# Two conditioned transformer layers with convolution, latent attention and squared-ReLU MLPs

A Trainium2 kernel in raw Bass, and a series of changes to it. Each change is traced through the code, then its result is given.

The kernel runs two layers over 1024 sample and 128 prompt tokens, a gated convolution in layer 0 and latent attention in layer 1, each followed by a squared-ReLU MLP of eight chunks. SP streams weight blocks into two slots, ACT rounds each into `w_hi`, Pool subtracts to get `w_lo`, and PE forms each product with these blocks as three float32r matmuls. PE fills numbered stages that alternate between PSUM banks 0–2 and 3–5 and raises `stage_done`; ACT or DVE empties a stage and raises `stage_free`. In an MLP chunk four up blocks yield `hid_hi` from ACT and `hid_lo` from DVE, and four down blocks of two stages each read them behind `hid_lo_done`. DVE computes modulation columns between these steps with `mod_next`, and `Place` turns program positions into semaphore counts inside the loops.

## The inputs

The reference program's inputs, by name, type and shape:

~~~text
x_prompt: float32 [1, 128, 1024]
x_sample: float32 [1, 1024, 1024]
cache_ckv: float32 [1, 1, 128, 256]
cache_kpe: float32 [1, 1, 128, 32]
c: float32 [1, 1024]
c_ctx: float32 [1024]
norm1_g: float32 [2, 1024]
norm2_g: float32 [2, 1024]
mod_w: float32 [2, 1024, 6144]
mod_b: float32 [2, 6144]
mlp_w1: float32 [2, 1024, 4096]
mlp_w2: float32 [2, 4096, 1024]
sc_w_in: float32 [1, 1024, 3072]
sc_conv_w: float32 [1, 3, 1024]
sc_conv_b: float32 [1, 1024]
sc_w_out: float32 [1, 1024, 1024]
mla_w_dq: float32 [1, 1024, 384]
mla_q_norm_g: float32 [1, 384]
mla_w_uq: float32 [1, 384, 1536]
mla_w_dkv: float32 [1, 1024, 288]
mla_kv_norm_g: float32 [1, 256]
mla_w_ukv: float32 [1, 256, 2048]
mla_qn_g: float32 [1, 96]
mla_kn_g: float32 [1, 96]
mla_w_o: float32 [1, 1024, 1024]
hy_w_in: float32 [0, 1024, 3072]
hy_conv_w: float32 [0, 3, 3072]
hy_conv_b: float32 [0, 3072]
hy_f_w0: float32 [0, 33, 64]
hy_f_b0: float32 [0, 64]
hy_f_w1: float32 [0, 64, 64]
hy_f_b1: float32 [0, 64]
hy_f_w2: float32 [0, 64, 64]
hy_f_b2: float32 [0, 64]
hy_f_w3: float32 [0, 64, 2048]
hy_sin_freq: float32 [0, 64]
hy_bias: float32 [0, 1024]
hy_w_out: float32 [0, 1024, 1024]
~~~

## The kernel

This version passes the check below. Parts that the changes do not touch are left out, as marked.

~~~python
from contextlib import ExitStack
import concourse.bass as bass
from concourse import mybir
from concourse.alu_op_type import AluOpType as ALU
ACT = mybir.ActivationFunctionType
AX_X = mybir.AxisListType.X
F32 = mybir.dt.float32
F32R = mybir.dt.float32r
ds = bass.ds
P = 128
D = 1024
KT = D // P
NS, NP = 1024, 128
N = NS + NP
NT = N // P
TB = 384
BANK = 512
FF = 4 * D
HT = 4
CHUNKS = FF // (HT * P)
MODS = 6 * KT
FIRST_MODS = 2 * KT
LATER_MODS = 2 * MODS - FIRST_MODS
EPS = 1e-6
HEADS, NOPE, ROPE, QK, VD = 16, 64, 32, 96, 64
QR, KVR = 384, 256
QT, CT = QR // P, KVR // P
KEYS = N + 128
KTILES = KEYS // P
PROMPT_K, CACHE_K = 8, 9
PAIRS = HEADS // 2
AUG = NT
QROWS = QK + AUG
SCALE = float(QK) ** -0.5
WSLOT = 1024
LAYERS = 2
STEPS = 19
STEP = [(k, q * 512, 512, q) for q in range(2) for k in (0, 1, 2, 3, 4, 5, 6, 7, CACHE_K)] + [(PROMPT_K, NS, NP, 2)]
PR = 3
LAG = 3
SPLIT_AT = 4
TURN_A = STEPS + 1
MAX_B, MAX_A = 0, TURN_A + 2
ROWS_B, ROWS_A = MAX_B + 13, MAX_A + 13
MLP_MODS = (0, 2, 3, 4, 5, 6)
SKEW = 2
BLOCKS_IN, BLOCKS_OUT, BLOCKS_CHUNK = 3 * KT, KT, 2 * HT
MLP_BLOCKS = CHUNKS * BLOCKS_CHUNK
B_IN = 0
B_OUT = B_IN + BLOCKS_IN
B_MLP0 = B_OUT + BLOCKS_OUT
B_LAT = B_MLP0 + MLP_BLOCKS
B_ATT = B_LAT + QT + CT + 1
B_WO = B_ATT + 2 * PAIRS
B_MLP1 = B_WO + BLOCKS_OUT
B_END = B_MLP1 + MLP_BLOCKS
VEC = {}
_row = 0
for _name, _rows in (("norm1_g", 2 * KT), ("norm2_g", 2 * KT), ("conv_w", 3 * KT), ("conv_b", KT),
                     ("c", KT), ("c_ctx", KT), ("q_norm_g", QT), ("kv_norm_g", CT)):
    VEC[_name] = (_row, _row + _rows)
    _row += _rows
VROWS = _row
def block_words(b):
    if B_ATT <= b < B_WO:
        return QT * 2 * QK + CT * 2 * NOPE if (b - B_ATT) % 2 == 0 else CT * 2 * VD
    return WSLOT
def raw_loaded(b):
    return 16 * (b // 2 + 1)
def block_stages(b):
    if B_ATT <= b < B_WO:
        return 0
    for start in (B_MLP0, B_MLP1):
        if start <= b < start + MLP_BLOCKS:
            return 1 if (b - start) % BLOCKS_CHUNK < HT else 2
    return 1
NORM_STAGES = {B_IN: 1, B_MLP0: 1, B_LAT: 1, B_LAT + QT + 1: 1, B_ATT: 1, B_MLP1: 1}
def stages_through(b):
    return sum(block_stages(k) for k in range(0, b + 1)) + sum(n for k, n in NORM_STAGES.items() if k <= b)
STAGES = 2 + stages_through(B_END - 1)
U_V, U_TURN, U_QK, U_MAX = 3, 6, 8, 1
U_PAIR = U_V + U_TURN + U_QK + U_MAX + U_TURN + U_MAX
U_LEAD = U_QK + U_TURN + U_MAX
def attention_released(b):
    p, odd = divmod(b - B_ATT, 2)
    if odd:
        return U_LEAD + p * U_PAIR + U_V
    return U_QK if p == 0 else U_LEAD + (p - 1) * U_PAIR + U_V + U_TURN + U_QK
class Place:
    def __init__(self, **at):
        self.at, self.step, self.i = dict(at), {}, None
    def enter(self, i, **step):
        self.i, self.step, self.entered = i, step, dict(self.at)
    def leave(self, turns):
# ... lines 95 to 99 left out
        self.i, self.step = None, {}
    def count(self, key, back=0, f=lambda n: n):
        n = self.at[key] - back
        v = f(n)
        if self.i is None or not self.step.get(key):
            return v
        return self.i * (f(n + self.step[key]) - v) + v
def build(nc, T, outs):
    y_t, new_ckv, new_kpe = outs
    with ExitStack() as ctx:
        def sem(name):
            return ctx.enter_context(nc.semaphore(name))
        cursor = [(nc.sbuf_base + 31) // 32 * 32]
        def at(name, shape, dt, offset):
            return nc.alloc_sbuf_tensor_at(name, shape, dt, offset=offset)
        def new(name, shape, dt=F32):
            words = 1
            for n in shape[1:]:
                words *= n
            t = at(name, shape, dt, cursor[0])
            cursor[0] += (words * 4 + 31) // 32 * 32
            return t
        ident = new("ident", [P, P])
        ones = new("ones", [P, P])
        eps = new("eps", [P, 1])
        vec = new("vec", [P, VROWS])
        mod_bias = new("mod_bias", [P, 2 * MODS])
        mod = new("mod", [P, 2 * MODS, 2])
        cond = new("cond", [P, KT, 2])
        cond_tmp = new("cond_tmp", [P, KT, 2])
        cond_row = new("cond_row", [P, 2, D])
        trig = at("trig", [P, 2, NT, ROPE], F32, cursor[0] - 2 * D * 4)
        kpe_rot = at("kpe_rot", [P, KTILES, ROPE], F32, cursor[0] - 2 * D * 4 + 2 * NT * ROPE * 4)
        sums = at("sums", [P, N], F32, cursor[0] - N * 4)
        assert 2 * D >= 2 * NT * ROPE + KTILES * ROPE + N
        mod_acc = new("mod_acc", [P, 2, 2])
        gain = new("gain", [P, 4, KT, 2])
        root = new("root", [P, NT])
        rstd = new("rstd", [P, N])
        rot_cos, rot_sin, rot_a, rot_b = (
            at(f"rot{k}", [P, NT, ROPE], F32, cursor[0] - N * 4 + k * NT * ROPE * 4) for k in range(4))
        kpe = new("kpe", [P, KTILES, ROPE])
        kpe_sq = new("kpe_sq", [P, KTILES])
        g_q = new("g_q", [P, QK])
        g_k = new("g_k", [P, QK])
        g_qk = new("g_qk", [P, NOPE])
        w_raw = [new(f"w_raw{s}", [P, WSLOT]) for s in range(2)]
        w_hi = [new(f"w_hi{s}", [P, WSLOT], F32R) for s in range(2)]
        w_lo = [new(f"w_lo{s}", [P, WSLOT], F32R) for s in range(2)]
        G0 = cursor[0]
        v32 = new("v32", [P, KT, N])
        hid_hi = at("hid_hi", [P, HT, N], F32R, G0)
        hid_lo = at("hid_lo", [P, HT, N], F32R, G0 + HT * N * 4)
        mod_first0 = at("mod_first0", [P, KT, WSLOT], F32, G0)
        ql = at("ql", [P, QT, N], F32, G0)
        ckv = at("ckv", [P, CT, KEYS], F32, G0 + QT * N * 4)
        kpe_t = at("kpe_t", [P, N], F32, G0 + QT * N * 4 + CT * KEYS * 4)
# ... lines 157 to 168 left out
        TW = N + 4
        tmp = [new(f"tmp{s}", [P, TW]) for s in range(3)]
        TOP = cursor[0]
# ... lines 172 to 191 left out
        ps = nc.alloc_psum_tensor("ps", [P, 8 * BANK], F32)
        def bank(k, n=BANK):
            return ps[:, k * BANK:k * BANK + n]
        def stage_ps(s):
            return ps[:, 3 * (s % 2) * BANK:3 * (s % 2 + 1) * BANK].rearrange("p (t n) -> p t n", t=3)[:, :, 0:TB]
        def mean_ps(s):
            b0 = (3 * (s % 2) + 2) * BANK + TB
            return ps[:, b0:b0 + NT]
        def parts(s, tile):
            v = stage_ps(s)
            return [(v[:, 0:2, :], tile[:, 0:2 * TB].rearrange("p (t n) -> p t n", t=2), 0),
                    (v[:, 2, 0:NS - 2 * TB], tile[:, 2 * TB:NS], 0),
                    (v[:, 2, NS - 2 * TB:TB], tile[:, NS:N], 1)]
        mod_prod = ps[:, 6 * BANK:8 * BANK]
        def cols3(tile):
            return tile.rearrange("p (t n) -> p t n", t=3)
        def unit_ps(k):
            return k % 3 * BANK
        def pv_ps(g, rows_, n):
            return ps[rows_, (5 + g % 3) * BANK:(5 + g % 3) * BANK + n]
        SEGS = ((0, NS, 0), (NS, N, 1))
# ... lines 213 to 265 left out
        x_dram = nc.dram_tensor("x_spill", [P, KT, N], F32, kind="Internal").ap()
# ... lines 267 to 269 left out
        def _(sp):
            L = Place(b=0, m=FIRST_MODS)
            def load(index, words=WSLOT):
                s = L.at["b"] % 2
                src = wall[ds(index, 1), :, 0:words].rearrange("a p n -> p (a n)")
# ... lines 275 to 278 left out
                L.at["b"] += 1
            def load_mod(index):
                s = L.at["m"] % 2
                src = mod_rows[ds(index, 1), :, :].rearrange("a p n -> p (a n)")
# ... lines 283 to 295 left out
            def load_in(f, m):
                for k in range(3):
                    load(f * 3 + k)
                    load_mod(m + k)
# ... lines 300 to 324 left out
            if LAYERS > 1:
# ... lines 326 to 328 left out
                sp.dma_start(trig[:, :, :, :], T["trig"]).then_inc(gains_in, 16)
                sp.wait_ge(stage_done, stages_through(B_LAT - 1))
                sp.dma_start(ckv[:, :, N:KEYS], T["cache_t"]).then_inc(cache_loaded, 16)
                for k in range(2, QT + CT + 1):
# ... lines 333 to 348 left out
            for j in range(KT):
                sp.wait_ge(stage_free, STAGES - KT + j + 1)
                sp.dma_start(y_t[:, j, :], x[:, j, :]).then_inc(y_stored, 16)
            sp.wait_ge(y_stored, 16 * KT)
        @block.gpsimd
        def _(pool):
            L = Place(b=0)
            A = Place(j=0)
            pool.memset(ones[:, 0:P // 2], 1.0).then_inc(ones_set, 1)
            pool.memset(ones[:, P // 2:P], 1.0).then_inc(stage_free, 1)
            pool.memset(eps[:, :], EPS).then_inc(stage_free, 1)
            def split_lo(words=WSLOT):
                s = L.at["b"] % 2
                pool.wait_ge(w_hi_done, L.count("b", -1))
                pool.tensor_tensor(w_lo[s][:, 0:words], w_raw[s][:, 0:words], w_hi[s][:, 0:words].bitcast(F32),
                                   ALU.subtract).then_inc(w_lo_done, 1)
                L.at["b"] += 1
            def split_pairs(n):
                with pool.Fori(0, n) as i:
                    L.enter(i, b=2)
                    split_lo()
                    split_lo()
                    L.leave(n)
# ... lines 372 to 413 left out
        def _(act):
            L = Place(b=0, s=2, hid=0, acc=0)
            C = dict(rms=0, t=0)
            A = Place(j=0, u=0, r=0, p=0)
            def split_hi(words=WSLOT):
                b = L.at["b"]
                s = b % 2
                act.wait_ge(w_loaded[s], L.count("b", 0, raw_loaded))
                if B_ATT <= b - 2 < B_WO:
                    act.wait_ge(unit_done, L.count("b", 2, attention_released))
                elif L.i is not None or b >= 2:
                    act.wait_ge(stage_done, L.count("b", 2, stages_through))
                act.activation(w_hi[s][:, 0:words], w_raw[s][:, 0:words], ACT.Copy).then_inc(w_hi_done, 1)
                L.at["b"] += 1
            def square(src, t, width):
                if L.i is not None or L.at["acc"] >= 2:
                    act.wait_ge(acc_done, L.count("acc", 1))
                act.activation(tmp[t][:, 0:N], src, ACT.Square, scale=width ** -0.5).then_inc(sq_done, 1)
                L.at["acc"] += 1
            def rms(src, n, width):
                for j in range(n):
                    square(src(j), j % 2, width)
                C["rms"] += 1
                act.wait_ge(mean_mm, C["rms"])
                act.activation(root[:, :], mean_ps(L.at["s"]), ACT.Sqrt, bias=eps[:, 0:1]).then_inc(mean_root, 1)
                act.wait_ge(stage_done, L.at["s"] - 1)
                act.activation(cols3(rstd[:, :]), stage_ps(L.at["s"]), ACT.Copy).then_inc(stage_free, 1)
                L.at["s"] += 1
            def norm(layer, which, sums=True):
                if sums:
                    rms(None, 0, D)
                shift = layer * MODS + 3 * which * KT
                for j in range(KT):
                    act.wait_ge(t_done, C["t"] + 1)
                    for a, z, c in SEGS:
                        ins = act.activation(h_hi[:, j, a:z], tmp[j % 2][:, a:z], ACT.Identity,
                                             bias=mod[:, shift + j, c:c + 1])
                    ins.then_inc(h_hi_done, 1)
                    C["t"] += 1
            def split_rows(src):
                for j in range(KT):
                    act.activation(h_hi[:, j, :], src[:, j, :], ACT.Copy).then_inc(h_hi_done, 1)
            def stream_square(j, t):
                act.wait_ge(stage_free, L.count("s"))
                square(x[:, ds(j, 1), :].rearrange("p a n -> p (a n)"), t, D)
            def out_blocks():
                with act.Fori(0, KT // 2) as i:
# ... lines 461 to 466 left out
            def chunk(split_last=True, squares=False):
                for k in range(2 * HT):
                    if k < HT:
                        act.wait_ge(stage_done, L.count("s", 1))
                        act.activation(cols3(tmp[0][:, 0:N]), stage_ps(L.at["s"]), ACT.Relu).then_inc(relu_done, 1)
                        L.at["s"] += 1
                        act.wait_ge(stage_free, L.count("s"))
                        act.activation(hid_hi[:, k, :], tmp[1][:, 0:N], ACT.Copy).then_inc(hid_hi_done, 1)
                        L.at["hid"] += 1
                    else:
                        for half in range(2):
                            L.at["s"] += 1
                            if squares:
                                stream_square(2 * (k - HT) + half, half)
                    if split_last or k < 2 * HT - 2:
                        split_hi()
            def mlp(layer):
                with act.Fori(0, CHUNKS - 1) as c:
                    L.enter(c, b=2 * HT, s=3 * HT, hid=HT)
                    chunk()
                    L.leave(CHUNKS - 1)
                last = layer == LAYERS - 1
                chunk(not last, not last)
            act.wait_ge(vec_loaded, 16)
            for k, name in enumerate(("c", "c_ctx")):
                a, z = VEC[name]
                ins = act.activation(cond_tmp[:, :, k], vec[:, a:z], ACT.Exp, scale=-1.0)
            ins.then_inc(cond_act, 1)
            act.wait_ge(row_mm, 1)
            act.activation(cond_row[:, :, :].rearrange("p c n -> p (c n)"), ps[:, 0:2 * D], ACT.Copy).then_inc(row_out, 1)
            def x_tile(j):
                act.wait_ge(x_loaded[j], 16)
                return x[:, j, :]
            rms(x_tile, KT, D)
            split_hi()
            split_hi()
            norm(0, 0, False)
            def in_blocks():
                for k in range(6):
                    if k % 3 == 0:
                        act.wait_ge(stage_done, L.count("s", 1))
                        act.wait_ge(stage_free, L.count("s"))
                        act.activation(cols3(tmp[0][:, 0:N]), stage_ps(L.at["s"]), ACT.Copy).then_inc(stage_free, 1)
                    L.at["s"] += 1
                    split_hi()
            with act.Fori(0, KT // 2) as i:
                L.enter(i, b=6, s=6)
                in_blocks()
                L.leave(KT // 2)
            act.wait_ge(stage_free, L.at["s"])
            split_rows(v32)
            out_blocks()
            norm(0, 1)
            mlp(0)
            if LAYERS > 1:
                def latent_high(hi, t, n):
                    for j in range(n):
                        act.wait_ge(t_done, C["t"] + 1)
                        act.activation(hi[:, j, :], t[:, j, :], ACT.Copy).then_inc(h_hi_done, 1)
                        C["t"] += 1
                norm(1, 0)
                for k in range(QT + CT + 1):
# ... lines 529 to 533 left out
                    if k == QT - 1:
                        act.wait_ge(stage_free, L.at["s"])
                        for j in range(QT):
                            square(ql[:, j, :], j % 2, QR)
                    if k == QT:
                        rms(None, 0, QR)
                    if k == QT + CT - 1:
                        act.wait_ge(stage_free, L.at["s"])
                        for j in range(CT):
                            square(ckv[:, j, 0:N], j % 2, KVR)
                act.wait_ge(stage_done, L.at["s"] - 2)
                latent_high(ql_hi, ql, QT)
                rms(None, 0, KVR)
# ... lines 547 to 551 left out
                def unit_high(out, in_):
                    act.wait_ge(unit_done, A.count("u", -1))
                    act.activation(out, in_, ACT.Copy).then_inc(unit_hi, 1)
                    A.at["u"] += 1
                def v_units(k):
                    for a, z in groups(KTILES, 4):
                        b0 = unit_ps(k)
                        unit_high(v_cols(v_hi, a, z), ps[:, b0:b0 + (z - a) * 2 * VD].rearrange(
                            "p (t h n) -> p t h n", h=2, n=VD))
                        k += 1
                def turn_units(k, s):
                    for dst, tiles in ((qT_hi[s], NT), (kT_hi[s], KTILES)):
                        for a, z in groups(tiles, 4):
                            b0 = unit_ps(k)
                            unit_high(dst[0:QK, a * P:z * P], ps[0:QK, b0:b0 + (z - a) * P])
                            k += 1
                def token_rstd():
                    act.wait_ge(ssq_done, A.count("r", -1))
                    act.activation(r_tok[:, :], ssq[:, :], ACT.Sqrt, bias=eps[:, 0:1]).then_inc(r_root, 1)
                    A.at["r"] += 1
                def step(head, j):
# ... lines 573 to 578 left out
                    act.wait_ge(p_exp, A.count("j", -1))
                    act.activation(p_hi[s][:, 0:n], p32[s][:, 0:n], ACT.Copy).then_inc(p_hi_done, 1)
                    A.at["j"] += 1
                def output(head, qb, p):
# ... lines 583 to 586 left out
                    done = PR + head * STEPS + (9, 18, 19)[qb]
                    act.wait_ge(p_free, A.count("p", 0, lambda n: 2 * STEPS * n + done))
                    if head == 0:
                        act.wait_ge(sums_used, A.count("p", 0, lambda n: 3 * n + qb + 1))
                    act.activation(o32[to, ds(p, 1), cols].rearrange("p a n -> p (a n)"), pv_ps(g, to, n), ACT.Copy)
                    act.activation(sums[to, cols], pv_ps(g, of, n), ACT.Copy).then_inc(o_free, 1)
                def pair(last, p):
                    for pos in range(2 * STEPS):
# ... lines 595 to 638 left out
        def _(pe):
            L = Place(b=0, s=2, hid=0)
            C = dict(turn=0, acc=0, h=0, rms=0)
            def three(outs, k, first, last, lhs, rhs):
                ins = None
                for n, (a, b) in enumerate(((0, 0), (0, 1), (1, 0))):
                    for out, cols in outs:
                        ins = pe.matmul(out, lhs[a], rhs[b](cols), start=first and n == 0, stop=last and n == 2)
                return ins
            def stage(w0, tiles, src, ready=None):
                s, slot = L.at["s"], L.at["b"] % 2
                pe.wait_ge(stage_free, L.count("s", 1))
                v = stage_ps(s)
                for k in range(tiles):
                    if ready:
                        ready(k)
                    w = w0(k)
                    ins = three([(v[:, t, :], t) for t in range(3)], k, k == 0, k == tiles - 1,
                                [w_hi[slot][:, w:w + P], w_lo[slot][:, w:w + P]],
                                [lambda t, r=r: r[:, k, t * TB:(t + 1) * TB] for r in src])
                ins.then_inc(stage_done, 1)
                L.at["s"] += 1
            def weights(ahead=0):
                pe.wait_ge(w_lo_done, L.count("b", -1 - ahead))
            def skewed_blocks(ready):
                for k in range(KT + SKEW):
                    for n in range(2):
                        t = k - n * SKEW
                        if not 0 <= t < KT:
                            continue
                        s, slot = L.at["s"] + n, (L.at["b"] + n) % 2
                        if t == 0:
                            weights(n)
                            pe.wait_ge(stage_free, L.count("s", 1 - n))
                        if n == 0:
                            ready(t)
                        v = stage_ps(s)
                        ins = three([(v[:, c, :], c) for c in range(3)], t, t == 0, t == KT - 1,
                                    [w_hi[slot][:, t * P:(t + 1) * P], w_lo[slot][:, t * P:(t + 1) * P]],
                                    [lambda c, h=h: h[:, t, c * TB:(c + 1) * TB] for h in (h_hi, h_lo)])
                        if t == KT - 1:
                            ins.then_inc(stage_done, 1)
                L.at["s"] += 2
                L.at["b"] += 2
            def h_block(ready=None):
                weights()
                stage(lambda k: k * P, KT, (h_hi, h_lo), ready)
                L.at["b"] += 1
            def h_ready(base):
                return lambda k: pe.wait_ge(h_lo_done, base + k + 1)
            def first_mod(m):
                b = 6 + m % 2
# ... lines 691 to 697 left out
            def cond_rows():
                for c in range(2):
                    for k in range(KT):
                        ins = pe.matmul(ps[:, c * D + k * P:c * D + (k + 1) * P],
                                        cond[:, k, c:c + 1].to_broadcast([P, P]), ident[:, :], start=True, stop=True)
                ins.then_inc(row_mm, 1)
            def turn(pieces, out_free):
                b = 6 + C["turn"] % 2
                if out_free > 0:
                    pe.wait_ge(turn_out, out_free)
                for k, (src, rows_) in enumerate(pieces):
                    ins = pe.transpose(ps[:, b * BANK + k * P:b * BANK + k * P + rows_], src, ident[0:rows_, 0:rows_])
                ins.then_inc(turn_mm, 1)
                C["turn"] += 1
            def sum_squares(n):
                s = L.at["s"]
                C["acc"] += n
                pe.wait_ge(acc_done, C["acc"])
                pe.wait_ge(stage_free, max(s - 1, 2))
                for t in range(NT):
                    ins = pe.matmul(mean_ps(s)[:, t:t + 1], tmp[2][:, t * P:(t + 1) * P], ones[:, 0:1],
                                    start=True, stop=True)
                ins.then_inc(mean_mm, 1)
                C["rms"] += 1
                pe.wait_ge(mean_inverse, C["rms"])
                for t in range(NT):
                    ins = pe.matmul(stage_ps(s)[:, t // 3, t % 3 * P:(t % 3 + 1) * P],
                                    root[:, t:t + 1].to_broadcast([P, P]), ident[:, :], start=True, stop=True)
                ins.then_inc(stage_done, 1)
                L.at["s"] += 1
            def chunk(behind_norm=None):
                if behind_norm:
                    skewed_blocks(behind_norm)
                for k in range(2 * HT):
                    if k < HT:
                        if not (behind_norm and k < 2):
                            h_block()
                    else:
                        weights()
                        for half in range(2):
                            def hid_ready(t):
                                pe.wait_ge(hid_lo_done, L.count("hid", -t - 1))
                            stage(lambda t: t * 2 * P + half * P, HT, (hid_hi, hid_lo),
                                  hid_ready if k == HT and half == 0 else None)
                        L.at["b"] += 1
                L.at["hid"] += HT
            def mlp():
                chunk(h_ready(C["h"]))
                with pe.Fori(1, CHUNKS) as c:
                    L.enter(c - 1, b=2 * HT, s=3 * HT, hid=HT)
                    chunk()
                    L.leave(CHUNKS - 1)
            pe.wait_ge(const_in, 32)
            pe.wait_ge(ones_set, 1)
            pe.wait_ge(cond_ready, 1)
            cond_rows()
            for m in range(KT):
                first_mod(m)
            pe.wait_ge(row_out, 1)
            sum_squares(KT)
            for m in range(KT, FIRST_MODS):
                first_mod(m)
            skewed_blocks(h_ready(0))
            for k in range(2, 6):
                h_block()
# ... lines 763 to 779 left out
            if LAYERS > 1:
# ... lines 781 to 793 left out
                A = Place(j=0, u=0, g=0, m=0, tok=0)
                C["h"] += QT + CT
                pe.wait_ge(h_lo_done, C["h"])
                pe.wait_ge(stage_free, L.at["s"])
                def unit(k):
                    back = 0 if k == 0 else 2
                    if A.i is not None or A.at["u"] > back:
                        pe.wait_ge(unit_free, A.count("u", back))
                    return unit_ps(k)
                def unit_end(ins):
                    ins.then_inc(unit_done, 1)
                    A.at["u"] += 1
                def qk_units(k):
# ... lines 807 to 818 left out
                    kv_units(k, 0, QT * 2 * QK)
                def kv_units(k, slot, w0):
                    for a, z in groups(KTILES, 4):
                        b0 = unit(k)
# ... lines 823 to 856 left out
                def max_unit(k):
                    pe.wait_ge(max_free, A.count("m"))
                    b0 = unit(k)
                    unit_end(pe.transpose(ps[0:NT, b0:b0 + P], row_max[:, :], ident[:, :]))
# ... lines 861 to 886 left out
                def pair(last):
# ... lines 888 to 894 left out
                    pe.wait_ge(unit_free, A.count("u", (0 if last else U_QK) + U_TURN))
                    def maxima(half):
                        for s, start in ((1, MAX_B), (0, MAX_A)):
                            t, off = divmod(half - 2 * start, 3)
                            if off == 0 and 0 <= t < NT and not (last and s == 0):
                                max_tile(s, t)
# ... lines 901 to 935 left out
            assert L.at["s"] == STAGES, L.at["s"]
        @block.vector
        def _(dve):
            L = Place(b=0, s=2, m=0, hid=0, acc=0)
            S = Place(n=0)
            C = dict(turn=0, t=0, h=0, rms=0)
            def own(ins):
                ins.then_inc(dve_self, 1)
                S.at["n"] += 1
                dve.wait_ge(dve_self, S.count("n"))
            def first_mod_out(m):
                dve.wait_ge(mod_mm, m + 1)
                dve.tensor_scalar(mod[:, m, :], bank(6 + m % 2, 2), mod_bias[:, m:m + 1], None,
                                  ALU.add).then_inc(mod_done, 1)
                L.at["m"] += 1
            def mod_next(index):
                slot = L.at["m"] % 2
                dve.wait_ge(m_loaded[slot], L.count("m", 0, lambda n: 16 * ((n - FIRST_MODS) // 2 + 1)))
                raw = mod_raw[slot][:, :]
                for c, product in enumerate((mod_prod, raw)):
                    ins = dve.tensor_tensor_reduce(product, raw, cond_row[:, c, :], 1.0, 0.0, ALU.mult, ALU.add,
                                                   mod_acc[:, slot, c:c + 1])
                own(ins)
                dve.tensor_scalar(mod[:, ds(index, 1), :].rearrange("p a c -> p (a c)"), mod_acc[:, slot, :],
                                  mod_bias[:, ds(index, 1)], None, ALU.add).then_inc(mod_done, 1)
                L.at["m"] += 1
            def turn_out_(outs):
                b = 6 + C["turn"] % 2
                dve.wait_ge(turn_mm, C["turn"] + 1)
                ins = outs(b * BANK)
                ins.then_inc(turn_out, 1)
                C["turn"] += 1
            def no_squares():
                own(dve.memset(tmp[2][:, 0:N], 0.0))
            def add_square(t):
                if L.i is not None or L.at["acc"] >= 1:
                    dve.wait_ge(acc_done, L.count("acc"))
                dve.wait_ge(sq_done, L.count("acc", -1))
                dve.tensor_tensor(tmp[2][:, 0:N], tmp[2][:, 0:N], tmp[t][:, 0:N], ALU.add).then_inc(acc_done, 1)
                L.at["acc"] += 1
            def inverse_root():
                C["rms"] += 1
                dve.wait_ge(mean_root, C["rms"])
                dve.reciprocal(root[:, :], root[:, :]).then_inc(mean_inverse, 1)
                L.at["s"] += 1
                dve.wait_ge(stage_free, L.at["s"])
            def norm(layer, which, sums=True):
                n = 2 * layer + which
                scale = layer * MODS + (3 * which + 1) * KT
                dve.wait_ge(mod_done, scale + KT)
                g0 = VEC["norm1_g" if which == 0 else "norm2_g"][0] + layer * KT
                gv = vec[:, g0:g0 + KT].unsqueeze(2).to_broadcast([P, KT, 2])
                own(dve.scalar_tensor_tensor(gain[:, n, :, :], mod[:, scale:scale + KT, :], 1.0, gv,
                                             ALU.add, ALU.mult))
                if sums:
                    inverse_root()
                shift = layer * MODS + 3 * which * KT
                def scaled(j):
                    if C["h"]:
                        dve.wait_ge(h_lo_done, C["h"])
                    for a, z, c in SEGS:
                        ins = dve.scalar_tensor_tensor(tmp[j % 2][:, a:z], x[:, j, a:z], gain[:, n, j, c:c + 1],
                                                       rstd[:, a:z], ALU.mult, ALU.mult)
                    ins.then_inc(t_done, 1)
                    C["t"] += 1
                scaled(0)
                for j in range(KT):
                    if j + 1 < KT:
                        scaled(j + 1)
                    C["h"] += 1
                    dve.wait_ge(t_done, C["t"] - (1 if j + 1 < KT else 0))
                    dve.wait_ge(h_hi_done, C["h"])
                    for a, z, c in SEGS:
                        ins = dve.scalar_tensor_tensor(h_lo[:, j, a:z], tmp[j % 2][:, a:z],
                                                       mod[:, shift + j, c:c + 1], h_hi[:, j, a:z].bitcast(F32),
                                                       ALU.add, ALU.subtract)
                    ins.then_inc(h_lo_done, 1)
            def low_rows(dst, src, hi, n):
                for j in range(n):
                    C["h"] += 1
                    dve.wait_ge(h_hi_done, C["h"])
                    dve.tensor_tensor(dst[:, j, :], src[:, j, :], hi[:, j, :].bitcast(F32),
                                      ALU.subtract).then_inc(h_lo_done, 1)
            def residual(j, gate):
                dve.wait_ge(stage_done, L.count("s", 1))
                dve.wait_ge(stage_free, L.count("s"))
                tile = x[:, ds(j, 1), :].rearrange("p a n -> p (a n)")
                for v, xt, c in parts(L.at["s"], tile):
                    ins = dve.scalar_tensor_tensor(xt, v, mod[:, ds(gate, 1), c:c + 1].rearrange("p a c -> p (a c)"), xt,
                                                   ALU.mult, ALU.add)
                ins.then_inc(stage_free, 1)
                L.at["s"] += 1
            def out_blocks(layer, mods):
# ... lines 1029 to 1039 left out
            def chunk(gate, m0, squares=False):
                for k in range(2 * HT):
                    if k < HT:
                        dve.wait_ge(stage_done, L.count("s", 1))
                        dve.wait_ge(relu_done, L.count("hid", -1))
                        if k == 0:
                            dve.wait_ge(stage_free, L.count("s"))
                        else:
                            dve.wait_ge(hid_lo_done, L.count("hid"))
                        dve.scalar_tensor_tensor(cols3(tmp[1][:, 0:N]), stage_ps(L.at["s"]), 0.0,
                                                 cols3(tmp[0][:, 0:N]), ALU.max, ALU.mult).then_inc(stage_free, 1)
                        L.at["s"] += 1
                        dve.wait_ge(stage_free, L.count("s"))
                        dve.wait_ge(hid_hi_done, L.count("hid", -1))
                        dve.tensor_tensor(hid_lo[:, k, :], tmp[1][:, 0:N], hid_hi[:, k, :].bitcast(F32),
                                          ALU.subtract).then_inc(hid_lo_done, 1)
                        L.at["hid"] += 1
                    else:
                        for half in range(2):
                            j = (k - HT) * 2 + half
                            residual(j, gate + j)
                            if squares:
                                add_square(half)
                    if m0 is not None and k in MLP_MODS:
                        mod_next(m0 + MLP_MODS.index(k))
            def mlp(layer, mods):
                gate = layer * MODS + 5 * KT
                dve.wait_ge(h_lo_done, C["h"])
                with dve.Fori(0, CHUNKS - 1) as c:
                    L.enter(c, s=3 * HT, hid=HT, m=6 if mods else 0)
                    S.enter(c, n=6 if mods else 0)
                    chunk(gate, c * 6 + MODS if mods else None)
                    S.leave(CHUNKS - 1)
                    L.leave(CHUNKS - 1)
                if layer < LAYERS - 1:
                    no_squares()
                chunk(gate, (CHUNKS - 1) * 6 + MODS if mods else None, layer < LAYERS - 1)
# ... lines 1077 to 1100 left out
            with dve.Fori(0, KT // 2) as i:
                L.enter(i, s=6, m=6)
                S.enter(i, n=12)
                for f in range(2):
                    mod_next(i * 6 + (FIRST_MODS + 3 * f))
                    L.at["s"] += 1
                    dve.wait_ge(stage_done, L.count("s", 1))
                    dve.wait_ge(stage_free, L.count("s"))
                    dst = [pad[:, 1:1 + 2 * TB].rearrange("p (t n) -> p t n", t=2),
                           pad[:, 1 + 2 * TB:1 + NS], pad[:, NS + 3:N + 3]]
                    for o, (v, g, _) in zip(dst, parts(L.at["s"], tmp[0])):
                        ins = dve.tensor_tensor(o, v, g, ALU.mult)
                    ins.then_inc(stage_free, 1)
                    L.at["s"] += 1
                    mod_next(i * 6 + (FIRST_MODS + 3 * f + 1))
                    dve.wait_ge(stage_free, L.count("s"))
                    col = [vec[:, ds(i * 2 + (taps + w * KT + f), 1)] for w in range(3)]
                    own(dve.tensor_scalar(tmp[2][:, 0:W2], pad[:, 0:W2], col[0],
                                          vec[:, ds(i * 2 + (bias0 + f), 1)], ALU.mult, ALU.add))
                    for w in (1, 2):
                        own(dve.scalar_tensor_tensor(tmp[2][:, 0:W2], pad[:, w:w + W2], col[w], tmp[2][:, 0:W2],
                                                     ALU.mult, ALU.add))
                    dve.wait_ge(stage_done, L.count("s", 1))
                    out = v32[:, ds(i * 2 + f, 1), :].rearrange("p a n -> p (a n)")
                    cv = [tmp[2][:, 0:2 * TB].rearrange("p (t n) -> p t n", t=2), tmp[2][:, 2 * TB:NS],
                          tmp[2][:, NS + 2:W2]]
                    for c, (v, o, _) in zip(cv, parts(L.at["s"], out)):
                        ins = dve.tensor_tensor(o, v, c, ALU.mult)
                    ins.then_inc(stage_free, 1)
                    L.at["s"] += 1
                    mod_next(i * 6 + (FIRST_MODS + 3 * f + 2))
# ... lines 1132 to 1137 left out
            if LAYERS > 1:
                norm(1, 0)
                def latent_out(dst):
                    dve.wait_ge(stage_done, L.at["s"] - 1)
                    dve.tensor_copy(cols3(dst), stage_ps(L.at["s"])).then_inc(stage_free, 1)
                    L.at["s"] += 1
                def sum_latent(n):
                    no_squares()
                    for j in range(n):
                        add_square(j % 2)
# ... lines 1148 to 1173 left out
                def halves(ap):
                    return ap.rearrange("p t (a s d) -> p t a s d", a=2, s=2)
                def gains(g, tiles):
                    return g[:, NOPE:QK].unsqueeze(1).to_broadcast([P, tiles, ROPE])
# ... lines 1178 to 1197 left out
                A = Place(j=0, u=0, g=0, m=0, r=0)
                def unit_out(ins):
                    ins.then_inc(unit_free, 1)
                    A.at["u"] += 1
                def unit_low(out, in_, hi):
                    A.at["hi"] += 1
                    dve.wait_ge(unit_hi, A.count("hi"))
                    unit_out(dve.tensor_tensor(out, in_, hi.bitcast(F32), ALU.subtract))
# ... lines 1206 to 1212 left out
                def turn_units(k, s):
                    for hi, lo, tiles in ((qT_hi[s], qT_lo[s], NT), (kT_hi[s], kT_lo[s], KTILES)):
                        for a, z in groups(tiles, 4):
                            b0 = unit_ps(k)
                            unit_low(lo[0:QK, a * P:z * P], ps[0:QK, b0:b0 + (z - a) * P], hi[0:QK, a * P:z * P])
                            k += 1
                def qk_units(k, before=None):
                    for i, (a, z) in enumerate(groups(NT, 2)):
                        if before is not None and i in (1, 3):
# ... lines 1222 to 1245 left out
                def squares_end():
                    k = ssq[:, 2 * NT:].rearrange("p (t h) -> p t h", h=2)
                    dve.tensor_tensor(k, k, kpe_sq[:, :].unsqueeze(2).to_broadcast([P, KTILES, 2]),
                                      ALU.add).then_inc(ssq_done, 1)
# ... lines 1250 to 1272 left out
                def max_out(t):
                    n = NP if t == NT - 1 else NS + P
                    dve.wait_ge(max_mm, A.count("m", -1))
                    dve.tensor_reduce(row_max[:, t:t + 1], ps[:, 0:n], AX_X, ALU.max).then_inc(max_free, 1)
                    A.at["m"] += 1
                def max_rows(k, s):
# ... lines 1279 to 1284 left out
                def over_sums(qb, p):
# ... lines 1286 to 1290 left out
                    if qb == 2:
                        A.at["g"] += 6
                def pair(first, last, before):
                    v_units(0)
                    turn_units(U_V, 1)
# ... lines 1296 to 1342 left out
def groups(n, size):
    return [(a, min(a + size, n)) for a in range(0, n, size)]
def v_cols(t, a, z):
    return t[:, a:z, :].rearrange("p t (g n) -> p t g n", g=3)[:, :, 0:3:2, :]
# ... lines 1347 to 1360 left out
def blocks_of(np, w, n=P):
    k, m = w.shape
    return w.reshape(k // P, P, m // n, n).transpose(2, 1, 0, 3).reshape(m // n, P, k // P * n)
def padded(np, blocks):
    out = np.zeros((len(blocks), P, WSLOT), np.float32)
    out[:, :, :blocks.shape[2]] = blocks
    return out
def laid_out(np, a):
    def mlp(l):
        w1 = blocks_of(np, a["mlp_w1"][l]).reshape(CHUNKS, HT, P, WSLOT)
        w2 = a["mlp_w2"][l].reshape(CHUNKS, HT, P, 4, 2 * P).transpose(0, 3, 2, 1, 4).reshape(CHUNKS, HT, P, WSLOT)
        return np.concatenate([w1, w2], 1).reshape(-1, P, WSLOT)
# ... lines 1373 to 1389 left out
_INS = ["x_prompt", "x_sample", "cache_ckv", "cache_kpe", "c", "c_ctx", "norm1_g", "norm2_g", "mod_w", "mod_b",
        "mlp_w1", "mlp_w2", "sc_w_in", "sc_conv_w", "sc_conv_b", "sc_w_out", "mla_w_dq", "mla_q_norm_g",
        "mla_w_uq", "mla_w_dkv", "mla_kv_norm_g", "mla_w_ukv", "mla_qn_g", "mla_kn_g", "mla_w_o"]
_OUTS = [((P, KT, N), "float32"), ((P, CT, NP), "float32"), ((1, 1, NP, ROPE), "float32")]
def kernel(**inputs):
# ... lines 1395 to 1401 left out
    for name, a in data.items():
        a = _np.ascontiguousarray(a)
        arrays[f"in_{name}_dram"] = a
        tensors[name] = nc.dram_tensor(f"in_{name}_dram", a.shape, mybir.dt.from_np(a.dtype), kind="ExternalInput").ap()
    for i, (shape, dtype) in enumerate(_OUTS):
        outs.append(nc.dram_tensor(f"out_{i}_dram", shape, mybir.dt.from_np(_np.dtype(dtype)), kind="ExternalOutput").ap())
# ... lines 1408 to 1414 left out
~~~

## The check

Each version is built for the chip and then run in the instruction-level simulator with its race detector on. The run must end, and the outputs must be finite and agree with the reference within bounds. A version can fail by a data race (a PSUM bank conflict among them), a semaphore race, a deadlock, NaN or inf, wrong values, a read of memory that it has not written, or a refusal by the build. The simulator fills memory that was never written with NaN and refuses most reads of bytes that still belong to an earlier tile.

## Change 1, to the kernel above

~~~diff
--- before.py
+++ after.py
@@ -44,6 +44,7 @@
 ROWS_B, ROWS_A = MAX_B + 13, MAX_A + 13
 MLP_MODS = (0, 2, 3, 4, 5, 6)
 SKEW = 2
+DOWN_ORDER = [(0, 0), (0, 1), (0, 2), (1, 0), (1, 1), (0, 3), (1, 2), (1, 3)]
 BLOCKS_IN, BLOCKS_OUT, BLOCKS_CHUNK = 3 * KT, KT, 2 * HT
 MLP_BLOCKS = CHUNKS * BLOCKS_CHUNK
 B_IN = 0
@@ -725,6 +726,23 @@
                                     root[:, t:t + 1].to_broadcast([P, P]), ident[:, :], start=True, stop=True)
                 ins.then_inc(stage_done, 1)
                 L.at["s"] += 1
+            def first_down_block():
+                weights()
+                slot = L.at["b"] % 2
+                for half, t in DOWN_ORDER:
+                    if t == 0:
+                        pe.wait_ge(stage_free, L.count("s", 1 - half))
+                    if half == 0:
+                        pe.wait_ge(hid_lo_done, L.count("hid", -t - 1))
+                    v = stage_ps(L.at["s"] + half)
+                    w = t * 2 * P + half * P
+                    ins = three([(v[:, c, :], c) for c in range(3)], t, t == 0, t == HT - 1,
+                                [w_hi[slot][:, w:w + P], w_lo[slot][:, w:w + P]],
+                                [lambda c, h=h: h[:, t, c * TB:(c + 1) * TB] for h in (hid_hi, hid_lo)])
+                    if t == HT - 1:
+                        ins.then_inc(stage_done, 1)
+                L.at["s"] += 2
+                L.at["b"] += 1
             def chunk(behind_norm=None):
                 if behind_norm:
                     skewed_blocks(behind_norm)
@@ -732,13 +750,12 @@
                     if k < HT:
                         if not (behind_norm and k < 2):
                             h_block()
+                    elif k == HT:
+                        first_down_block()
                     else:
                         weights()
                         for half in range(2):
-                            def hid_ready(t):
-                                pe.wait_ge(hid_lo_done, L.count("hid", -t - 1))
-                            stage(lambda t: t * 2 * P + half * P, HT, (hid_hi, hid_lo),
-                                  hid_ready if k == HT and half == 0 else None)
+                            stage(lambda t: t * 2 * P + half * P, HT, (hid_hi, hid_lo))
                         L.at["b"] += 1
                 L.at["hid"] += HT
             def mlp():
~~~

The first down-projection block of each chunk moves into a new `first_down_block`, which interleaves the matmuls of its two stages in `DOWN_ORDER`. Two things are to be checked: whether every read of `hid_hi` and `hid_lo`, in either half, follows a sufficient `hid_lo_done` wait, and whether the two open accumulations keep to PSUM banks already released through `stage_free` and raise `stage_done` in stage order.

DVE writes `hid_lo[:, k, :]` after `dve.wait_ge(hid_hi_done, L.count("hid", -1))` and then raises `hid_lo_done`, so a count of H + t + 1, with H for `L.at["hid"]`, covers tile t of both buffers. `first_down_block` waits for that count before each half-0 entry. `DOWN_ORDER` puts (1, 0), (1, 1) and (1, 2) behind (0, 2), and (1, 3) behind (0, 3). Half 1 and the later blocks therefore read only tiles that PE has already waited for.

Pool gives `stage_free` two start increments and each stage one, so release of stage n lifts it to n + 1. With s the pair's first stage, half 0 waits for s - 1 and half 1 for s: the releases of s - 2 and s - 1, made by DVE's `ALU.max` instructions at k = 2 and 3. `stage_ps` gives s and s + 1 disjoint sets of three banks. By the Trainium skill's PSUM page `start` clears bits in one bank only, and matmuls complete in program order. (0, 3) precedes (1, 3), so `stage_done` rises for s first.

Verdict: it passes the check.

Result: the version passed the check.

## Change 2, on top of change 1

~~~diff
--- before.py
+++ after.py
@@ -750,8 +750,6 @@
                     if k < HT:
                         if not (behind_norm and k < 2):
                             h_block()
-                    elif k == HT:
-                        first_down_block()
                     else:
                         weights()
                         for half in range(2):
~~~

The `k == HT` branch that calls `first_down_block` is removed from PE's `chunk`, so that block goes through the generic branch with the others. Two things are to be checked: whether PE's remaining waits order every read of `hid_hi` and `hid_lo` after the writes by ACT and DVE, and whether `L.at["s"]` and `L.at["b"]` still advance by two stages and one block there.

On trip k DVE issues the `ALU.max` multiply, which raises `stage_free`, and then the subtract into `hid_lo[:, k, :]`, which raises `hid_lo_done`. With S the chunk's first stage, the first down stage is S + 4. PE now waits there for `weights()` and, inside `stage`, for `stage_free` at S + 3. Release of stage n lifts that semaphore to n + 1, so this is DVE's multiply at k = 2. That multiply had itself waited for tile 1's `hid_lo_done`, so tiles 0 and 1 are covered.

The subtract for tile 2 comes after that multiply, and `weights()` follows Pool and ACT, whose waits for this block reach no later DVE instruction than that multiply. At t = 2 of half 0, `hid_hi` is safe because ACT copies it before splitting this block's weights. The next product, `w_hi` with `hid_lo`, reads tile 2 with nothing ordering DVE's write: a data race. Tile 3 of half 0 is equally bare but is read later.

The generic branch calls `stage` twice and runs `L.at["b"] += 1`, so two stages and one block still pass; the counts agree.

Verdict: it fails with a data race.

Result: the version failed with a data race.

~~~text
RaceCondition: Single-core race (core 0)
READ(hid_lo_82) without proper synchronization with prior op WRITE(hid_lo_82) which is DVE instruction #385, but this READ is only synchronized with DVE instructions through #384.
Prior Instruction I-9045 : DVE TensorTensor wait:S[hid_hi_done]>=R[DVE_tmp_9036] out=[dt.float32r@hid_lo_82_set+2304:[[4608, 128], [1, 1152]]] in=[dt.float32@tmp1_99_set:[[1156, 128], [1, 1152]], dt.float32@hid_hi_81_set+2304:[[4608, 128], [1, 1152]]] op=AluOpType.subtract  update:S[hid_lo_done]++1
Current Instruction I-3929 :  PE Matmult out=[dt.float32@ps_set:[[4096, 128], [1, 384]]] in=[dt.float32r@hid_lo_82_set+2304:[[4608, 128], [1, 384]], dt.float32r@w_hi0_76_set+512:[[1024, 128], [1, 128]]] start_tensor_calc=False stop_tensor_calc=False tile_size=(128, 128) tile_position=(0, 0) 
~~~

## Change 3, to the kernel above

~~~diff
--- before.py
+++ after.py
@@ -132,7 +132,7 @@
         kpe_rot = at("kpe_rot", [P, KTILES, ROPE], F32, cursor[0] - 2 * D * 4 + 2 * NT * ROPE * 4)
         sums = at("sums", [P, N], F32, cursor[0] - N * 4)
         assert 2 * D >= 2 * NT * ROPE + KTILES * ROPE + N
-        mod_acc = new("mod_acc", [P, 2, 2])
+        mod_acc = new("mod_acc", [P, 2])
         gain = new("gain", [P, 4, KT, 2])
         root = new("root", [P, NT])
         rstd = new("rstd", [P, N])
@@ -954,9 +954,9 @@
                 raw = mod_raw[slot][:, :]
                 for c, product in enumerate((mod_prod, raw)):
                     ins = dve.tensor_tensor_reduce(product, raw, cond_row[:, c, :], 1.0, 0.0, ALU.mult, ALU.add,
-                                                   mod_acc[:, slot, c:c + 1])
+                                                   mod_acc[:, c:c + 1])
                 own(ins)
-                dve.tensor_scalar(mod[:, ds(index, 1), :].rearrange("p a c -> p (a c)"), mod_acc[:, slot, :],
+                dve.tensor_scalar(mod[:, ds(index, 1), :].rearrange("p a c -> p (a c)"), mod_acc[:, :],
                                   mod_bias[:, ds(index, 1)], None, ALU.add).then_inc(mod_done, 1)
                 L.at["m"] += 1
             def turn_out_(outs):
~~~

`mod_acc` loses its slot dimension, so every `mod_next` call accumulates into the same two columns. Two things are to be checked: whether each `tensor_tensor_reduce` write to `mod_acc` is ordered after the previous call's `tensor_scalar` read, back-to-back calls included, and whether the buffers allocated after `mod_acc` and the overlays placed from `cursor[0]` still have the addresses and sizes they need.

`mod_next` issues two `tensor_tensor_reduce` instructions into columns 0 and 1 of `mod_acc`, then `own(ins)`, then the `tensor_scalar` that reads both columns and raises `mod_done`. `own` waits on `dve_self` for the second reduce and covers nothing behind it. In the loop, at `f` = 0, the first call ends with that read. DVE then waits on `stage_done` and `stage_free` for PE's stage and ACT's copy, multiplies three pieces into `pad` and enters the second call. That call waits for `m_loaded[slot]`, a DMA count, and overwrites column 0. No semaphore raised by the read is waited for in between, so the two race. The Trainium skill's VectorE page measures the opposite order, a same-engine read after a write, so it does not settle whether a chip would be harmed here; the detector demands the semaphore. The back-to-back calls between `f` = 0 and `f` = 1 share this gap, later.

`new` rounds 16 bytes and 8 bytes alike up to 32. Buffers after `mod_acc` and overlays from `cursor[0]` keep their places.

Verdict: it fails with a data race.

Result: the version failed with a data race.

~~~text
RaceCondition: Single-core race (core 0)
WRITE(mod_acc_61) without proper synchronization with prior op READ(mod_acc_61) which is DVE instruction #72, but this WRITE is only synchronized with DVE instructions through #71.
Prior Instruction I-8535 : DVE TensorScalarPtr out=[dt.float32@mod_54_set:R[DVE_tmp_8533][[192, 128], [1, 2]]] in=[dt.float32@mod_acc_61_set:[[2, 128], [1, 2]], dt.float32@mod_bias_53_set:R[DVE_tmp_8538][[96, 128], [1, 1]]] op0=AluOpType.add reverse0=False op1=AluOpType.bypass reverse1=False apply_transpose=False is_tensor_scalar_addr=False is_scalar_tensor_tensor=False is_tensor_tensor_scan=False negate_second_output=False  update:S[mod_done]++1
[cut]
~~~
